# A change to a kernel

A Trainium2 kernel in Tile for eight cores. Each change is traced through the code before it is run; then its result is given, and at the end why.

## The inputs

From the reference program:

~~~python
D_MODEL = 2048
BATCH = 1
SEQ = 512
DEPTH = 1
EXPAND = 2
D_MIX = EXPAND * D_MODEL
W_CONV = D_MIX // 2
W_ATTN = D_MIX - W_CONV
HEAD_DIM = 128
N_HEADS = W_ATTN // HEAD_DIM
CONV_WIDTH = 31
Q_BLOCK = 128
LN_EPS = 1e-5
DN_ALPHA = (2.0 * DEPTH) ** 0.25
DN_BETA = (8.0 * DEPTH) ** -0.25
SPLIT_SIZES = (
    W_CONV,
    W_CONV,
    W_CONV,
    W_ATTN,
    W_ATTN,
    W_ATTN,
    N_HEADS,
    W_ATTN,
)
D_IN = sum(SPLIT_SIZES)
kernel_name = "hybrid_conformer_conv_fox_attn_deepnorm"
_drawn_inputs = setup_float32
def setup_float32(seed: int = 0) -> dict:
    key = jax.random.key(0)
    ks = jax.random.split(key, 12)
    x = jax.random.normal(ks[0], (BATCH, SEQ, D_MODEL), jnp.float32)
    w_in = jax.random.normal(ks[1], (D_MODEL, D_IN), jnp.float32) * D_MODEL ** -0.5
    b_small = 0.02 * jax.random.normal(ks[2], (D_IN,), jnp.float32)
    b_forget = 2.0 + 2.0 * jax.random.uniform(ks[3], (N_HEADS,), jnp.float32)
    f_off = sum(SPLIT_SIZES[:6])
    b_in = b_small.at[f_off:f_off + N_HEADS].set(b_forget)
    w_dw = jax.random.normal(ks[4], (CONV_WIDTH, W_CONV), jnp.float32) * CONV_WIDTH ** -0.5
    b_dw = 0.02 * jax.random.normal(ks[5], (W_CONV,), jnp.float32)
    g_conv_norm = 1.0 + 0.05 * jax.random.normal(ks[6], (W_CONV,), jnp.float32)
    b_conv_norm = 0.02 * jax.random.normal(ks[7], (W_CONV,), jnp.float32)
    w_out = jax.random.normal(ks[8], (D_MIX, D_MODEL), jnp.float32) * (D_MIX ** -0.5) * DN_BETA
    b_out = 0.02 * jax.random.normal(ks[9], (D_MODEL,), jnp.float32)
    g_post = 1.0 + 0.05 * jax.random.normal(ks[10], (D_MODEL,), jnp.float32)
    b_post = 0.02 * jax.random.normal(ks[11], (D_MODEL,), jnp.float32)
    return {"x": x, "w_in": w_in, "b_in": b_in, "w_dw": w_dw, "b_dw": b_dw,
            "g_conv_norm": g_conv_norm, "b_conv_norm": b_conv_norm,
            "w_out": w_out, "b_out": b_out, "g_post": g_post, "b_post": b_post}
def setup_float32(seed=0):
    import zlib
    import numpy as np
    out = dict(_drawn_inputs(seed))
    spreads = {}
    factors = {'b_dw': 8.0, 'g_conv_norm': 7.41, 'b_conv_norm': 28.145, 'b_out': 3.336, 'b_post': 2.912}
    for name, (base, spread) in spreads.items():
        noise = np.random.default_rng([zlib.crc32(name.encode()), seed]).standard_normal(out[name].shape)
        drawn = base * np.exp(spread * noise) if base else spread * noise
        out[name] = __import__('jax').numpy.asarray(drawn.astype(out[name].dtype))
    for name, factor in factors.items():
        out[name] = (out[name] * factor).astype(out[name].dtype)
    return out
def setup_inputs():
    return {k: jnp.asarray(v).astype(jnp.bfloat16) for k, v in setup_float32(0).items()}
~~~

## The kernel

This version passes the check below.

~~~python
import math
import concourse.bass as bass
from concourse.libnrt import PhysicalAddress, get_dma_mask_from_physical, logical_to_physical_core_id
from concourse import mybir
F32 = mybir.dt.float32
BF16 = mybir.dt.bfloat16
ALU = mybir.AluOpType
ACTF = mybir.ActivationFunctionType
AX = mybir.AxisListType
ENG = mybir.EngineType
GROUPS = [list(range(8))]
ALL = ("core_a", "core_b", "hbm")
D = 2048
S = 512
EPS = 1e-5
ALPHA = 2.0 ** 0.25
SCALE = 1.0 / math.sqrt(128.0)
NB = 5
NT = 31 - 4 * NB
def input_shard_spec():
    return {
        "w_dw": (None, ALL),
        "b_dw": (ALL,),
        "g_conv_norm": (ALL,),
        "b_conv_norm": (ALL,),
        "w_out": (None, ALL),
        "b_out": (ALL,),
    }
def kernel(tc, ins, outs):
    nc = tc.nc
    x, w_in, b_in = ins["x"], ins["w_in"], ins["b_in"]
    w_dw, w_out = ins["w_dw"], ins["w_out"]
    out = outs[0]
    x2 = x[0]
    with (
        tc.sbuf_pool(name="big", bufs=1) as big,
        tc.sbuf_pool(name="work", bufs=2) as work,
        tc.tile_pool(name="dram", bufs=1, space=bass.MemoryType.DRAM) as dpool,
        tc.psum_pool(name="ps", bufs=1) as ps,
    ):
        sched = tc.manual_schedule(engines={ENG.PE, ENG.Activation, ENG.DVE, ENG.Pool, ENG.SP})
        sched.__enter__()
        wu = big.tile([128, S], BF16, name="wu")
        nc.vector.memset(wu[:], 0.0)
        xT = big.tile([128, 16, S], BF16, name="xT", tag="B")
        def load_xT(r0, c):
            nc.sync.dma_start_transpose(out=xT[:, c * 4:c * 4 + 4, r0:r0 + 256],
                                        in_=x2[r0:r0 + 256, c * 512:c * 512 + 512])
        load_xT(0, 0)
        pid = nc.sync.partition_id()
        pidp = nc.gpsimd.partition_id()
        pida = nc.scalar.partition_id()
        ident = big.tile([128, 128], BF16, name="ident")
        nc.gpsimd.memset(ident[:], 0.0)
        nc.gpsimd.affine_select(out=ident[:], in_=ident[:], compare_op=ALU.not_equal, fill=1.0, base=0,
                                pattern=[[-1, 128]], channel_multiplier=1)
        negmask = big.tile([128, 128], BF16, name="negmask")
        nc.gpsimd.memset(negmask[:], 0.0)
        nc.gpsimd.affine_select(out=negmask[:], in_=negmask[:], compare_op=ALU.is_ge, fill=-1e30, base=0,
                                pattern=[[-1, 128]], channel_multiplier=1)
        tri = big.tile([128, 128], BF16, name="tri")
        nc.gpsimd.memset(tri[:], 1.0)
        nc.gpsimd.affine_select(out=tri[:], in_=tri[:], compare_op=ALU.is_ge, fill=0.0, base=0,
                                pattern=[[1, 128]], channel_multiplier=-1)
        onesb = big.tile([128, 128], BF16, name="onesb")
        nc.gpsimd.memset(onesb[:], 1.0)
        sel_conv = big.tile([31, 4, NB], BF16, name="sel_conv")
        nc.gpsimd.memset(sel_conv[:], 0.0)
        nc.gpsimd.affine_select(out=sel_conv[:], in_=sel_conv[:], compare_op=ALU.not_equal, fill=1.0, base=-30,
                                pattern=[[1, 4], [4, NB]], channel_multiplier=1)
        OFF = dict(gv=0, gg=2048, gc=4096, q=6144, k=8192, v=10240, ga=12304)
        w3 = w_in[:, :].rearrange("(k p) c -> p k c", p=128)
        W = {}
        def load_w(name, parts=2, eng=nc.sync, pid=pid, which=None):
            wd = 258 if name == "v" else 256
            if name not in W:
                W[name] = big.tile([128, 16, wd], BF16, name="w_" + name, tag="w", bufs=4)
            t = W[name]
            n = 16 // parts
            for j in which or range(parts):
                eng.dma_start(out=t[:, j * n:(j + 1) * n, 0:256],
                              in_=w3[:, j * n:(j + 1) * n, bass.ds(pid * 256 + OFF[name], 256)])
            if name == "v":
                nc.sync.dma_start(out=t[:, :, 256:258], in_=w3[:, :, bass.ds(pid * 2 + 12288, 2)])
        rows = big.tile([128, 256], BF16, name="rows")
        nc.vector.memset(rows[:], 0.0)
        wd_sb = big.tile([31, 256], BF16, name="wd_sb")
        bvf = big.tile([128, 258], BF16, name="bvf")
        bsec = b_in[0:12288].rearrange("(s c) -> s c", c=2048)
        nc.gpsimd.dma_start(out=rows[0:6, :], in_=bsec[:, bass.ds(pidp * 256, 256)])
        nc.gpsimd.dma_start(out=rows[6:7, :], in_=b_in[bass.ds(pidp * 256 + 12304, 256)].unsqueeze(0))
        for i, nm in enumerate(("b_dw", "g_conv_norm", "b_conv_norm")):
            nc.gpsimd.dma_start(out=rows[7 + i:8 + i, :], in_=ins[nm][:].unsqueeze(0))
        nc.gpsimd.dma_start(out=wd_sb[:], in_=w_dw[:, :])
        nc.gpsimd.dma_start(out=rows[10:10 + NT, :], in_=w_dw[0:NT, :])
        load_w("gg", 4, nc.scalar, pida, (0,))
        load_xT(256, 0)
        load_w("gv", 4, which=(0,))
        for c in range(1, 4):
            load_xT(0, c)
            load_w("gg", 4, which=(c,))
            load_xT(256, c)
            load_w("gv", 4, which=(c,))
        load_w("v", 4)
        nc.sync.dma_start(out=bvf[:, 0:256], in_=b_in[bass.ds(pid * 256 + 10240, 256)].partition_broadcast(128))
        nc.sync.dma_start(out=bvf[:, 256:258], in_=b_in[bass.ds(pid * 2 + 12288, 2)].partition_broadcast(128))
        load_w("q")
        wo = big.tile([128, 32, 256], BF16, name="wo")
        wo3 = w_out[:, :].rearrange("(k p) c -> p k c", p=128)
        pvec = big.tile([128, 3, 256], BF16, name="pvec")
        def mm_tile():
            return ps.tile([128, S], F32, name="mm", tag="mm", bufs=4)
        def s_tile():
            return ps.tile([128, S], F32, name="pS", tag="S", bufs=2)
        warm = s_tile()
        for _ in range(8):
            nc.tensor.matmul(warm[:], lhsT=wu[:, 0:128], rhs=wu[:], start=True, stop=True)
        pgg = [mm_tile() for _ in range(2)]
        pgv = [mm_tile() for _ in range(2)]
        def glu_mm(name, p, s0, s1, k0=0, k1=16):
            for kk in range(k0, k1):
                for ct in range(2):
                    nc.tensor.matmul(p[ct][:, s0:s1], lhsT=W[name][:, kk, ct * 128:(ct + 1) * 128],
                                     rhs=xT[:, kk, s0:s1], start=kk == 0 and s0 == 0, stop=kk == 15 and s1 == S)
        for c in range(4):
            glu_mm("gg", pgg, 0, 256, 4 * c, 4 * c + 4)
            glu_mm("gg", pgg, 256, 512, 4 * c, 4 * c + 4)
            if c < 3:
                glu_mm("gv", pgv, 0, 512, 4 * c, 4 * c + 4)
        colv = big.tile([128, 2, 10 + NT], F32, name="colv")
        hcol = big.tile([128, 2, 10 + NT], F32, name="hcol")
        qcol = big.tile([128, 2, 10 + NT], F32, name="qcol")
        def col_vectors():
            pc = ps.tile([128, 2, 128], BF16, name="pc", tag="sm", bufs=1)
            for ct in range(2):
                nc.tensor.transpose(pc[:, ct, :], rows[:, ct * 128:(ct + 1) * 128], ident[:])
            nc.vector.tensor_copy(colv[:], pc[:, :, 0:10 + NT])
            nc.vector.tensor_scalar(hcol[:], colv[:], 0.5, None, ALU.mult)
            nc.vector.tensor_scalar(qcol[:], colv[:], 0.25, None, ALU.mult)
        w4 = big.tile([128, 8 * NB], F32, name="w4")
        mask32 = big.tile([128, 32], F32, name="mask32")
        wst = big.tile([128, 8 * NB, 32], BF16, name="wst")
        def dw_weights():
            w4p = ps.tile([128, 8, NB], F32, name="w4p", tag="sm", bufs=1)
            for j in range(4):
                for g in range(8):
                    nc.tensor.matmul(w4p[32 * j:32 * j + 32, g, :], lhsT=wd_sb[:, 32 * g:32 * g + 32],
                                     rhs=sel_conv[:, j, :], start=True, stop=True, tile_position=(0, 32 * j))
            nc.vector.tensor_scalar(w4[:], w4p[:].rearrange("p a b -> p (a b)"), 0.5, None, ALU.mult)
            nc.vector.tensor_reduce(mask32[:], ident[:].rearrange("p (j c) -> p c j", j=4), AX.X, ALU.add)
        def proj_steps(name, ct, done):
            box = []
            def step(kk):
                if kk == 0:
                    box.append(mm_tile())
                p = box[0]
                nc.tensor.matmul(p[:], lhsT=W[name][:, kk, ct * 128:(ct + 1) * 128], rhs=xT[:, kk, :],
                                 start=kk == 0, stop=kk == 15)
                if kk == 15:
                    done(p)
            return [lambda kk=kk: step(kk) for kk in range(16)]
        def run(steps):
            for f in steps:
                f()
        u = big.tile([128, 2, 544], BF16, name="u")
        nc.gpsimd.memset(u[:, :, 0:32], 0.0)
        tg = []
        def glu_tanh():
            for ct in range(2):
                t = work.tile([128, S], F32, name="tg")
                nc.scalar.activation(t[:], pgg[ct][:], ACTF.Tanh, bias=hcol[:, ct, 1:2], scale=0.5)
                nc.vector.tensor_scalar(t[:], t[:], 1.0, None, ALU.add)
                tg.append(t)
        u_d = dpool.tile([256, 544], BF16, name="u_d")
        u4 = big.tile([128, 8, 540], BF16, name="u4", tag="U")
        col_vectors()
        glu_tanh()
        glu_mm("gv", pgv, 0, 512, 12, 14)
        dw_weights()
        glu_mm("gv", pgv, 0, 512, 14, 16)
        for ct in range(2):
            nc.vector.scalar_tensor_tensor(u[:, ct, 32:544], pgv[ct][:], colv[:, ct, 0:1], tg[ct][:], ALU.add, ALU.mult)
            nc.gpsimd.dma_start(out=u_d[ct * 128:(ct + 1) * 128, :], in_=u[:, ct, :])
        for j in range(4):
            nc.gpsimd.dma_start(out=u4[32 * j:32 * j + 32, :, :],
                                in_=u_d[:, 4 - j:544 - j].rearrange("(g c) s -> c g s", c=32))
        load_w("k", 2, nc.gpsimd, pidp)
        nc.gpsimd.dma_start(out=pvec[:, 0, :], in_=ins["b_out"][:].partition_broadcast(128))
        for i, nm in enumerate(("g_post", "b_post")):
            nc.gpsimd.dma_start(out=pvec[:, 1 + i, :], in_=ins[nm][bass.ds(pidp * 256, 256)].partition_broadcast(128))
        xr = big.tile([128, 3, 256], BF16, name="xr")
        nc.gpsimd.dma_start(out=xr[:], in_=x2[0:384, bass.ds(pidp * 256, 256)].rearrange("(t p) c -> p t c", p=128))
        xr3 = big.tile([64, 2, 256], BF16, name="xr3")
        nc.gpsimd.dma_start(out=xr3[:], in_=x2[384:512, bass.ds(pidp * 256, 256)].rearrange("(t p) c -> p t c", p=64))
        c_sb = big.tile([128, 2, S], F32, name="c_sb", tag="U2")
        taps = [(t, ct) for t in range(NT) for ct in range(2)]
        def conv_taps(n):
            for _ in range(n):
                t, ct = taps.pop(0)
                src, w = u[:, ct, 2 + t:2 + t + S], hcol[:, ct, 10 + t:11 + t]
                if t == 0:
                    nc.vector.tensor_scalar(c_sb[:, ct, :], src, w, colv[:, ct, 7:8], ALU.mult, ALU.add)
                else:
                    nc.vector.scalar_tensor_tensor(c_sb[:, ct, :], src, w, c_sb[:, ct, :], ALU.mult, ALU.add)
        conv_taps(2)
        sst = big.tile([128, 8], F32, name="sst")
        srecv = big.tile([128, 8, 8], F32, name="srecv")
        y = {}
        yg = {}
        yga = big.tile([128, 2, 8, S], BF16, name="yga")
        ygc = big.tile([128, 2, 8, S], BF16, name="ygc")
        for i, nm in enumerate(("a0", "a1", "c0", "c1")):
            y[nm] = big.tile([128, S], BF16, name="y_" + nm)
            yg[nm] = (yga, ygc)[i // 2][:, i % 2]
        nc.gpsimd.tensor_tensor(wst[:], w4[:].unsqueeze(2).to_broadcast([128, 8 * NB, 32]),
                                    mask32[:].unsqueeze(1).to_broadcast([128, 8 * NB, 32]), ALU.mult)
        cctx = tc.collective(replica_groups=GROUPS, shared_outs=[srecv[:], yga[:], ygc[:]], sems=7, stream="y")
        cc = cctx.__enter__()
        vS = big.tile([128, 4, 256], BF16, name="vS")
        fl = big.tile([128, 2, 4], F32, name="fl")
        for st in range(4):
            p = mm_tile()
            for kk in range(16):
                nc.tensor.matmul(p[:, 0:258], lhsT=xT[:, kk, st * 128:(st + 1) * 128], rhs=W["v"][:, kk, :],
                                 start=kk == 0, stop=kk == 15)
            nc.vector.tensor_tensor(vS[:, st, :], p[:, 0:256], bvf[:, 0:256], ALU.add)
            nc.vector.tensor_tensor(fl[:, :, st], p[:, 256:258], bvf[:, 256:258], ALU.add)
            if st < 3:
                conv_taps((2, 2, 3)[st])
        fa = big.tile([128, 8], F32, name="fa")
        fl2 = fl[:].rearrange("p h t -> p (h t)")
        nc.vector.scalar_tensor_tensor(fa[:], fl2, -1.0, fl2, ALU.mult, ALU.max)
        nc.scalar.activation(fa[:], fa[:], ACTF.Exp, scale=-1.0)
        nc.scalar.activation(fa[:], fa[:], ACTF.Ln, bias=1.0)
        conv_taps(2)
        lf = big.tile([128, 8], F32, name="lf")
        nc.vector.scalar_tensor_tensor(lf[:], fl2, 0.0, fa[:], ALU.min, ALU.subtract)
        lsp = big.tile([128, 3, 8], BF16, name="lsp")
        for i in range(3):
            nc.vector.tensor_copy(lsp[:, i, :], lf[:])
            if i < 2:
                nc.vector.tensor_tensor(lf[:], lf[:], lsp[:, i, :], ALU.subtract)
        qT = big.tile([128, 2, S], BF16, name="qT")
        kT = big.tile([128, 2, S], BF16, name="kT")
        qb0 = big.tile([128, 1], F32, name="qb0")
        nc.vector.tensor_scalar(qb0[:], colv[:, 0, 3:4], SCALE, None, ALU.mult)
        def q_done(h):
            if h == 0:
                return lambda p: nc.scalar.activation(qT[:, 0, :], p[:], ACTF.Identity, bias=qb0[:], scale=SCALE)
            return lambda p: nc.vector.tensor_scalar(qT[:, h, :], p[:], colv[:, h, 3:4], SCALE, ALU.add, ALU.mult)
        def k_done(h):
            if h == 0:
                return lambda p: nc.scalar.activation(kT[:, 0, :], p[:], ACTF.Identity, bias=colv[:, 0, 4:5], scale=1.0)
            return lambda p: nc.vector.tensor_scalar(kT[:, h, :], p[:], colv[:, h, 4:5], None, ALU.add)
        run(proj_steps("q", 0, q_done(0)))
        pcum = ps.tile([128, 24], F32, name="pcum", tag="sm", bufs=1)
        nc.tensor.matmul(pcum[:], lhsT=tri[:], rhs=lsp[:].rearrange("p i x -> p (i x)"), start=True, stop=False)
        lsv = lsp[:].rearrange("p i (h t) -> p (i h) t", t=4)
        for t in range(3):
            nc.tensor.matmul(pcum[:].rearrange("p (x t) -> p x t", t=4)[:, :, t + 1:4], lhsT=onesb[:],
                             rhs=lsv[:, :, t:t + 1].to_broadcast([128, 6, 3 - t]), start=False, stop=t == 2)
        cumr = big.tile([128, 8], F32, name="cumr")
        nc.vector.tensor_reduce(cumr[:], pcum[:].rearrange("p (i x) -> p x i", i=3), AX.X, ALU.add)
        cum_d = dpool.tile([8, 128], F32, name="cum_d")
        nc.sync.dma_start(out=cum_d[:, :].rearrange("a b -> b a"), in_=cumr[:])
        cumb = big.tile([128, 2, S], F32, name="cumb", tag="K")
        nc.sync.dma_start(out=cumb[:].rearrange("p h s -> p (h s)"),
                          in_=cum_d[:, :].rearrange("a b -> (a b)").partition_broadcast(128))
        load_w("ga", 8)
        load_w("gc", 8)
        conv_taps(len(taps))
        run(proj_steps("k", 0, k_done(0)))
        cumd = big.tile([128, 2, S], F32, name="cumd", tag="CD")
        for h in range(2):
            nc.gpsimd.tensor_tensor(cumd[:, h, :].rearrange("p (t k) -> p t k", t=4),
                                    cumb[:, h, :].rearrange("p (t k) -> p t k", t=4),
                                    negmask[:].unsqueeze(1).to_broadcast([128, 4, 128]), ALU.subtract)
        cbq = big.tile([128, 4, S], BF16, name="cbq", tag="C")
        cq = cbq[:, 2:4]
        for ct in range(2):
            p = mm_tile()
            for b in range(NB):
                for g4 in range(4):
                    g = ct * 4 + g4
                    nc.tensor.matmul(p[32 * g4:32 * g4 + 32, :], lhsT=wst[:, g * NB + b, :],
                                     rhs=u4[:, g, 28 - 4 * b:28 - 4 * b + S], start=b == 0, stop=b == NB - 1,
                                     tile_position=(0, 32 * g4))
            nc.vector.tensor_tensor(c_sb[:, ct, :], p[:], c_sb[:, ct, :], ALU.add)
            nc.scalar.activation(cq[:, ct, :], c_sb[:, ct, :], ACTF.Square)
        nc.vector.tensor_tensor(cbq[:, 0, :], c_sb[:, 0, :], c_sb[:, 1, :], ALU.add)
        nc.vector.tensor_tensor(cbq[:, 1, :], cq[:, 0, :], cq[:, 1, :], ALU.add)
        tres = big.tile([128, 3, 256], F32, name="tres")
        tres3 = big.tile([64, 2, 256], F32, name="tres3")
        G = {}
        held = {}
        def gate_done(name, ct):
            def f(p):
                held[name, ct] = p
            return f
        def gate_a(ct):
            t = work.tile([128, S], F32, name="tg")
            nc.scalar.activation(t[:], held["ga", ct][:], ACTF.Tanh, bias=hcol[:, ct, 6:7], scale=0.5)
            if ct == 0:
                zb = work.tile([128, S], F32, name="vb")
                nc.scalar.activation(zb[:], held["ga", ct][:], ACTF.Identity, bias=colv[:, ct, 6:7], scale=1.0)
                G["z"] = zb
            G[ct] = t
        def gate_b():
            g = big.tile([128, S], F32, name="g_ga0", tag="m3")
            nc.vector.scalar_tensor_tensor(g[:], G[0][:], 1.0, G["z"][:], ALU.add, ALU.mult)
            G[0] = g
        SEND = dict(a0=1, c0=2, a1=3, c1=4)
        def send_y(nm, lo=0, hi=S):
            sem = cc.sems[SEND[nm] + (2 if lo else 0)]
            inc = cc.remote_dma_broadcast_einops(yg[nm][:, :, lo:hi], y[nm][:, lo:hi], remote_sem=sem,
                                                 repeat="R p s -> S p R s")
            cc.wait_inc(sem, inc, acquire=[yg[nm][:, :, lo:hi]])
        fill = proj_steps("q", 1, q_done(1)) + proj_steps("k", 1, k_done(1))
        for ct in range(2):
            for nm in ("ga", "gc"):
                fill += proj_steps(nm, ct, gate_done(nm, ct))
        def fl_(n):
            for _ in range(n):
                if fill:
                    fill.pop(0)()
        def conv_stats():
            p = ps.tile([128, 8], F32, name="pst", tag="sm", bufs=1)
            for i in range(2):
                for st in range(4):
                    nc.tensor.matmul(p[:, i * 4 + st:i * 4 + st + 1], lhsT=cbq[:, i, st * 128:(st + 1) * 128],
                                     rhs=onesb[:, 0:1], start=True, stop=True)
            nc.vector.tensor_copy(sst[:], p[:])
        cn = {}
        mr = big.tile([128, 2, 4], F32, name="mr")
        mr_d = dpool.tile([8, 128], F32, name="mr_d")
        mb = big.tile([128, 2, S], F32, name="mb", tag="m0")
        def conv_moments():
            tot, lo, e2 = (big.tile([128, w], F32, name=nm) for nm, w in (("ctot", 8), ("clo", 4), ("ce2", 4)))
            nc.vector.tensor_reduce(tot[:], srecv[:].rearrange("p r j -> p j r"), AX.X, ALU.add)
            nc.vector.tensor_scalar(mr[:, 0, :], tot[:, 0:4], 1.0 / D, None, ALU.mult)
            nc.vector.tensor_scalar(e2[:], tot[:, 4:8], 1.0 / D, None, ALU.mult)
            nc.vector.tensor_tensor(lo[:], mr[:, 0, :], mr[:, 0, :], ALU.mult)
            nc.vector.tensor_tensor(e2[:], e2[:], lo[:], ALU.subtract)
            nc.vector.tensor_scalar(e2[:], e2[:], 0.0, EPS, ALU.max, ALU.add)
            nc.scalar.activation(e2[:], e2[:], ACTF.Sqrt)
            nc.vector.reciprocal(mr[:, 1, :], e2[:])
            nc.sync.dma_start(out=mr_d[:, :].rearrange("a b -> b a"), in_=mr[:].rearrange("p a b -> p (a b)"))
            nc.sync.dma_start(out=mb[:].rearrange("p a s -> p (a s)"),
                              in_=mr_d[:, :].rearrange("a b -> (a b)").partition_broadcast(128))
            for j in (3, 2, 1, 0):
                nc.sync.dma_start(out=wo[:, j * 8:(j + 1) * 8, :], in_=wo3[:, j * 8:(j + 1) * 8, :])
        def conv_norm_a():
            for ct in range(2):
                d = c_sb[:, ct, :]
                nc.gpsimd.tensor_tensor(d, d, mb[:, 0, :], ALU.subtract)
                nc.gpsimd.tensor_tensor(d, d, mb[:, 1, :], ALU.mult)
        def conv_norm_b(ct):
            d = c_sb[:, ct, :]
            t = work.tile([128, S], F32, name="tg")
            nc.scalar.activation(t[:], d, ACTF.Tanh, bias=hcol[:, ct, 9:10], scale=hcol[:, ct, 8:9])
            nc.gpsimd.tensor_scalar(d, d, qcol[:, ct, 8:9], qcol[:, ct, 9:10], ALU.mult, ALU.add)
            cn[ct] = t
        def conv_norm_c(ct):
            t2 = big.tile([128, S], F32, name=f"cn{ct}")
            nc.vector.scalar_tensor_tensor(t2[:], cn[ct][:], 1.0, c_sb[:, ct, :], ALU.add, ALU.mult)
            cn[ct] = t2
        def y_conv(ct):
            p = held["gc", ct]
            t = work.tile([128, S], F32, name="tg")
            nc.scalar.activation(t[:], p[:], ACTF.Tanh, bias=hcol[:, ct, 2:3], scale=0.5)
            w = work.tile([128, S], F32, name="vb")
            nc.vector.scalar_tensor_tensor(w[:], p[:], colv[:, ct, 2:3], cn[ct][:], ALU.add, ALU.mult)
            for lo, hi in ((0, 256), (256, 512)) if ct else ((0, 512),):
                nc.vector.scalar_tensor_tensor(y[f"c{ct}"][:, lo:hi], t[:, lo:hi], 1.0, w[:, lo:hi], ALU.add, ALU.mult)
                send_y(f"c{ct}", lo, hi)
        st_ = {}
        def att_s(h, qb):
            nk = (qb + 1) * 128
            p = ps.tile([128, S], F32, name="pS", tag="S", bufs=2)
            k0 = nk - 128
            nc.tensor.matmul(p[:, 0:nk], lhsT=qT[:, h, k0:nk], rhs=kT[:, h, 0:nk], start=True, stop=True)
            lg = work.tile([128, S], F32, name="lg")
            if qb:
                nc.vector.tensor_tensor(lg[:, 0:k0], p[:, 0:k0], cumb[:, h, 0:k0], ALU.subtract)
            nc.vector.tensor_tensor(lg[:, k0:nk], p[:, k0:nk], cumd[:, h, k0:nk], ALU.subtract)
            mx = work.tile([128, 1], F32, name="mx")
            nc.vector.tensor_reduce(mx[:], lg[:, 0:nk], AX.X, ALU.max, negate=True)
            st_[h, qb] = (lg, mx)
        def att_e(h, qb):
            nk = (qb + 1) * 128
            lg, mx = st_[h, qb]
            pe = work.tile([128, S], BF16, name="pe", bufs=3)
            rs = work.tile([128, 1], F32, name="rs", bufs=3)
            nc.scalar.activation(pe[:, 0:nk], lg[:, 0:nk], ACTF.Exp, bias=mx[:], scale=1.0, accum_out=rs[:])
            st_[h, qb] = (pe, rs)
        def att_n(h, qb):
            nk = (qb + 1) * 128
            pe, rs = st_[h, qb]
            nc.vector.reciprocal(rs[:], rs[:])
            nc.vector.tensor_scalar(pe[:, 0:nk], pe[:, 0:nk], rs[:], 0.5, ALU.mult, ALU.mult)
        def att_pt(h, qb):
            pe, _ = st_[h, qb]
            pt = ps.tile([128, 8, 128], BF16, name="pt", tag="tr", bufs=1)
            for kb in range(qb + 1):
                nc.tensor.transpose(pt[:, kb, :], pe[:, kb * 128:(kb + 1) * 128], ident[:])
            pts = work.tile([128, 4, 128], BF16, name="pts")
            nc.scalar.copy(pts[:, 0:qb + 1, :], pt[:, 0:qb + 1, :])
            st_[h, qb] = pts
        po = {}
        def att_pv(h, qb):
            nk = (qb + 1) * 128
            if qb == 0:
                po[h] = mm_tile()
            pts = st_[h, qb]
            for kb in range(qb + 1):
                nc.tensor.matmul(po[h][:, qb * 128:nk], lhsT=vS[:, kb, h * 128:(h + 1) * 128], rhs=pts[:, kb, :],
                                 start=kb == 0, stop=kb == qb)
        def y_attn0():
            nc.vector.tensor_tensor(y["a0"][:], po[0][:], G[0][:], ALU.mult)
            send_y("a0")
        def y_attn1(lo, hi):
            if lo == 0:
                G["w"] = work.tile([128, S], F32, name="vb")
            w = G["w"]
            nc.vector.tensor_copy(w[:, lo:hi], po[1][:, lo:hi])
            nc.vector.scalar_tensor_tensor(w[:, lo:hi], held["ga", 1][:, lo:hi], colv[:, 1, 6:7], w[:, lo:hi], ALU.add,
                                           ALU.mult)
            nc.vector.scalar_tensor_tensor(y["a1"][:, lo:hi], G[1][:, lo:hi], 1.0, w[:, lo:hi], ALU.add, ALU.mult)
            send_y("a1", lo, hi)
        fl_(12)
        conv_stats()
        inc = cc.remote_dma_broadcast_einops(srecv[:], sst[:], remote_sem=cc.sems[0], repeat="R p j -> S p R j")
        cc.wait_inc(cc.sems[0], inc, acquire=[srecv[:]])
        nc.gpsimd.tensor_scalar(tres[:], xr[:], ALPHA, None, ALU.mult)
        nc.gpsimd.tensor_tensor(tres[:], tres[:], pvec[:, 0, :].unsqueeze(1).to_broadcast([128, 3, 256]), ALU.add)
        nc.gpsimd.tensor_scalar(tres3[:], xr3[:], ALPHA, None, ALU.mult)
        nc.gpsimd.tensor_tensor(tres3[:], tres3[:], pvec[0:64, 0, :].unsqueeze(1).to_broadcast([64, 2, 256]), ALU.add)
        SEQ = [(h, qb) for h in range(2) for qb in range(4)]
        fl_(4)
        att_s(0, 0)
        conv_moments()
        att_e(0, 0)
        fl_(4)
        att_s(0, 1)
        att_n(0, 0)
        att_e(0, 1)
        fl_(4)
        extra = {
            4: (lambda: conv_norm_b(0),),
            5: (lambda: conv_norm_c(0), lambda: conv_norm_b(1), lambda: gate_a(0)),
            6: (gate_b, y_attn0),
            7: (lambda: y_conv(0),),
            8: (lambda: conv_norm_c(1),),
            9: (lambda: gate_a(1),),
        }
        for i in range(2, 10):
            n = 7 if i < 3 else 5 if i < 4 else 4
            if i < 8:
                att_s(*SEQ[i])
            if i - 1 < 8:
                att_n(*SEQ[i - 1])
            fl_(n)
            att_pt(*SEQ[i - 2])
            if i == 2:
                conv_norm_a()
            if i < 8:
                att_e(*SEQ[i])
            fl_(n)
            for f in extra.get(i, ()):
                f()
            att_pv(*SEQ[i - 2])
        y_attn1(0, 256)
        y_attn1(256, 512)
        fl_(200)
        y_conv(1)
        cctx.__exit__(None, None, None)
        dummy = work.tile([1, 1], F32, name="dummy")
        nc.scalar.activation(dummy[:], y["c1"][0:1, 0:1], ACTF.Square)
        nc.scalar.activation(dummy[:], dummy[:], ACTF.Sqrt)
        KBASE = dict(a0=16, a1=17, c0=0, c1=1)
        op = {}
        def out_part(st, nm, lo=0, hi=8):
            if st not in op:
                op[st] = s_tile() if st < 2 else mm_tile()
            for R in range(lo, hi):
                nc.tensor.matmul(op[st][:, 0:256], lhsT=yg[nm][:, R, st * 128:(st + 1) * 128],
                                 rhs=wo[:, KBASE[nm] + 2 * R, :], start=nm == "a0" and R == 0,
                                 stop=nm == "c1" and R == 7)
        def out_part3(a, nm):
            if (3, a) not in op:
                op[3, a] = mm_tile()
            r0 = 384 + 64 * a
            for R in range(8):
                for h in range(2):
                    nc.tensor.matmul(op[3, a][64 * h:64 * h + 64, 0:128], lhsT=yg[nm][:, R, r0:r0 + 64],
                                     rhs=wo[:, KBASE[nm] + 2 * R, h * 128:h * 128 + 128],
                                     start=nm == "a0" and R == 0, stop=nm == "c1" and R == 7,
                                     tile_position=(0, 64 * h))
        finB = big.tile([128, 3, 8, 256], BF16, name="finB", tag="B")
        finC = big.tile([64, 2, 8, 256], BF16, name="finC")
        strecv = {st: big.tile([128, 8, 2] if st < 3 else [64, 8, 4], F32, name=f"strecv{st}")[:] for st in range(5)}
        stats = big.tile([128, 3, 2], F32, name="stats")
        stat3 = [big.tile([64, 4], F32, name=f"stat3{a}") for a in range(2)]
        res = {st: big.tile([128, 256], F32, name=f"res{st}")[:] for st in range(3)}
        res.update({3 + a: big.tile([64, 256], F32, name=f"res{3 + a}")[:] for a in range(2)})
        fin = {st: finB[:, st] for st in range(3)}
        fin.update({3 + a: finC[:, a] for a in range(2)})
        rows_of = {0: (0, 128), 1: (128, 256), 2: (256, 384), 3: (384, 448), 4: (448, 512)}
        tctx = tc.collective(replica_groups=GROUPS, shared_outs=[*strecv.values(), finB[:], finC[:]], sems=11, stream="t")
        ct_ = tctx.__enter__()
        def tail_a(st, mid=None):
            sq = work.tile([128, 256], F32, name="sq")
            if st < 3:
                nc.vector.scalar_tensor_tensor(res[st], op[st][:, 0:256], 1.0, tres[:, st, :], ALU.mult, ALU.add,
                                               accum_out=stats[:, st, 0:1])
                nc.scalar.activation(sq[:], res[st], ACTF.Square, scale=math.sqrt(D), accum_out=stats[:, st, 1:2])
                return
            a = st - 3
            for h in range(2):
                r = res[st][:, h * 128:h * 128 + 128]
                nc.vector.scalar_tensor_tensor(r, op[3, a][64 * h:64 * h + 64, 0:128], 1.0,
                                               tres3[:, a, h * 128:h * 128 + 128], ALU.mult, ALU.add,
                                               accum_out=stat3[a][:, h:1 + h])
                if h == 0:
                    nc.scalar.activation(sq[0:64, 0:128], r, ACTF.Square, scale=math.sqrt(D),
                                         accum_out=stat3[a][:, 2 + h:3 + h])
                else:
                    if mid:
                        mid()
                    nc.vector.scalar_tensor_tensor(sq[0:64, 128:256], r, float(D), r, ALU.mult, ALU.mult,
                                                   accum_out=stat3[a][:, 2 + h:3 + h])
        def tail_b(st):
            inc = ct_.remote_dma_broadcast_einops(strecv[st], stats[:, st, :] if st < 3 else stat3[st - 3][:],
                                                  remote_sem=ct_.sems[st], repeat="R p j -> S p R j")
            ct_.wait_inc(ct_.sems[st], inc, acquire=[strecv[st]])
        def norm(st):
            n = 128 if st < 3 else 64
            tot, rstd, mu, ex2 = (big.tile([128, w], F32, name=f"{nm}{st}")[0:n]
                                  for nm, w in (("tot", 2), ("rstd", 1), ("mu", 1), ("ex2", 1)))
            if st < 3:
                nc.vector.tensor_reduce(tot, strecv[st].rearrange("p r j -> p j r"), AX.X, ALU.add)
            else:
                nc.vector.tensor_reduce(tot, strecv[st].rearrange("p r (j h) -> p j r h", h=2), AX.XY, ALU.add)
            yield
            nc.vector.tensor_scalar(mu, tot[:, 0:1], 1.0 / D, None, ALU.mult)
            nc.vector.tensor_scalar(ex2, tot[:, 1:2], 1.0 / (D * D), EPS, ALU.mult, ALU.add)
            yield
            nc.vector.scalar_tensor_tensor(rstd, tot[:, 0:1], tot[:, 0:1], tot[:, 1:2], ALU.mult, ALU.min)
            nc.scalar.activation(rstd, rstd, ACTF.Sqrt, bias=ex2, scale=-1.0 / (D * D))
            yield
            nc.vector.scalar_tensor_tensor(res[st], res[st], mu, pvec[0:n, 1, :], ALU.subtract, ALU.mult)
            yield
            nc.vector.reciprocal(rstd, rstd)
            yield
            for c in (slice(0, 248), slice(248, 256)) if st == 1 else (slice(0, 256),):
                nc.vector.scalar_tensor_tensor(fin[st][:, 0, c], res[st][:, c], rstd, pvec[0:n, 2, c], ALU.mult, ALU.add)
                yield
        sent = []
        def tail_d(st):
            sem, src = ct_.sems[5 + st], fin[st][:, 0, :]
            lo, hi = rows_of[st]
            sent.append(src)
            for arm in tc.SwitchCoreId([ENG.Pool, ENG.SP], n=128):
                rank = arm.logical % 8
                phys0 = logical_to_physical_core_id(arm.logical - rank, arm.node_id_4, trn_type="TRN2")
                pa = PhysicalAddress.from_phys(phys0)
                if rank == 0:
                    total = 0
                    for r2 in range(1, 8):
                        ph = logical_to_physical_core_id(arm.logical + r2, arm.node_id_4, trn_type="TRN2")
                        total += bin(get_dma_mask_from_physical(ph, phys0)).count("1")
                    ct_.wait_inc(sem, total, acquire=[fin[st][:, 1:8, :]])
                    nc.sync.dma_start(out=out[0, lo:hi, :], in_=fin[st].rearrange("p r c -> p (r c)"))
                else:
                    mask = get_dma_mask_from_physical(arm.pa.phys, phys0)
                    ct_.remote_dma(fin[st][:, rank, :], src, remote_sem=sem, pid=pa.pnc, routing_id=pa.rid,
                                   dma_engine_mask=mask, local_sem=ct_.sems[10])
                    if st == 4:
                        ct_.wait_inc(ct_.sems[10], bin(mask).count("1") * len(sent), acquire_for_writing=sent,
                                     block_collective=True)
        def step(g, n=1):
            for _ in range(n):
                next(g)
        ORD = ("a0", "c0", "a1", "c1")
        for nm in ORD[:3]:
            for st in (0, 1):
                out_part(st, nm)
        out_part(2, "a0", 0, 2)
        for st in (0, 1):
            out_part(st, "c1")
            tail_a(st)
            tail_b(st)
        out_part(2, "a0", 2, 8)
        for nm in ORD[1:]:
            out_part(2, nm)
        n0, n1, n2, n3, n4 = (norm(st) for st in range(5))
        step(n0, 5)
        step(n1, 3)
        step(n0)
        tail_d(0)
        step(n1, 3)
        tail_a(2)
        tail_b(2)
        for nm in ORD:
            out_part3(0, nm)
        step(n2, 3)
        tail_a(3, lambda: step(n1))
        tail_d(1)
        tail_b(3)
        step(n2, 3)
        tail_d(2)
        for nm in ORD:
            out_part3(1, nm)
        step(n3, 2)
        tail_a(4, lambda: step(n3))
        tail_b(4)
        step(n3, 3)
        tail_d(3)
        step(n4, 6)
        tail_d(4)
        tctx.__exit__(None, None, None)
        sched.__exit__(None, None, None)
~~~

## The check

Each version is built for the chip and then run in the instruction-level simulator with its race detector on. The run must end, and the outputs must be finite and agree with the reference within bounds. A version can fail by a data race, a semaphore race, a deadlock, NaN or inf, wrong values, a read of memory that it has not written, or a refusal by the build. The simulator fills memory that was never written with NaN and refuses most reads of bytes that still belong to an earlier tile. Tile gives a tile its slot at its first write; tiles of one tag take their slots in the order in which the code first writes them, while other ready work may be reordered; a deadlock over slots is found when the kernel is built.

## Change 1, to the kernel above

~~~diff
--- before.py
+++ after.py
@@ -316,9 +316,8 @@
                                                  repeat="R p s -> S p R s")
             cc.wait_inc(sem, inc, acquire=[yg[nm][:, :, lo:hi]])
         fill = proj_steps("q", 1, q_done(1)) + proj_steps("k", 1, k_done(1))
-        for ct in range(2):
-            for nm in ("ga", "gc"):
-                fill += proj_steps(nm, ct, gate_done(nm, ct))
+        for nm, ct in (("ga", 0), ("gc", 0), ("gc", 1), ("ga", 1)):
+            fill += proj_steps(nm, ct, gate_done(nm, ct))
         def fl_(n):
             for _ in range(n):
                 if fill:
@@ -370,9 +369,8 @@
             nc.scalar.activation(t[:], p[:], ACTF.Tanh, bias=hcol[:, ct, 2:3], scale=0.5)
             w = work.tile([128, S], F32, name="vb")
             nc.vector.scalar_tensor_tensor(w[:], p[:], colv[:, ct, 2:3], cn[ct][:], ALU.add, ALU.mult)
-            for lo, hi in ((0, 256), (256, 512)) if ct else ((0, 512),):
-                nc.vector.scalar_tensor_tensor(y[f"c{ct}"][:, lo:hi], t[:, lo:hi], 1.0, w[:, lo:hi], ALU.add, ALU.mult)
-                send_y(f"c{ct}", lo, hi)
+            nc.vector.scalar_tensor_tensor(y[f"c{ct}"][:], t[:], 1.0, w[:], ALU.add, ALU.mult)
+            send_y(f"c{ct}")
         st_ = {}
         def att_s(h, qb):
             nk = (qb + 1) * 128
@@ -448,9 +446,9 @@
         extra = {
             4: (lambda: conv_norm_b(0),),
             5: (lambda: conv_norm_c(0), lambda: conv_norm_b(1), lambda: gate_a(0)),
-            6: (gate_b, y_attn0),
-            7: (lambda: y_conv(0),),
-            8: (lambda: conv_norm_c(1),),
+            6: (lambda: y_conv(0), gate_b, y_attn0),
+            7: (lambda: conv_norm_c(1),),
+            8: (lambda: y_conv(1),),
             9: (lambda: gate_a(1),),
         }
         for i in range(2, 10):
@@ -459,24 +457,23 @@
                 att_s(*SEQ[i])
             if i - 1 < 8:
                 att_n(*SEQ[i - 1])
-            fl_(n)
+            fl_(n + 3 if i == 2 else n)
             att_pt(*SEQ[i - 2])
             if i == 2:
                 conv_norm_a()
             if i < 8:
                 att_e(*SEQ[i])
-            fl_(n)
+            fl_(n - 3 if i == 2 else n)
             for f in extra.get(i, ()):
                 f()
             att_pv(*SEQ[i - 2])
         y_attn1(0, 256)
         y_attn1(256, 512)
-        fl_(200)
-        y_conv(1)
         cctx.__exit__(None, None, None)
         dummy = work.tile([1, 1], F32, name="dummy")
-        nc.scalar.activation(dummy[:], y["c1"][0:1, 0:1], ACTF.Square)
+        nc.scalar.activation(dummy[:], y["a1"][0:1, 511:512], ACTF.Square)
         nc.scalar.activation(dummy[:], dummy[:], ACTF.Sqrt)
+        ORD = ("c0", "a0", "c1", "a1")
         KBASE = dict(a0=16, a1=17, c0=0, c1=1)
         op = {}
         def out_part(st, nm, lo=0, hi=8):
@@ -484,8 +481,8 @@
                 op[st] = s_tile() if st < 2 else mm_tile()
             for R in range(lo, hi):
                 nc.tensor.matmul(op[st][:, 0:256], lhsT=yg[nm][:, R, st * 128:(st + 1) * 128],
-                                 rhs=wo[:, KBASE[nm] + 2 * R, :], start=nm == "a0" and R == 0,
-                                 stop=nm == "c1" and R == 7)
+                                 rhs=wo[:, KBASE[nm] + 2 * R, :], start=nm == ORD[0] and R == 0,
+                                 stop=nm == ORD[3] and R == 7)
         def out_part3(a, nm):
             if (3, a) not in op:
                 op[3, a] = mm_tile()
@@ -494,7 +491,7 @@
                 for h in range(2):
                     nc.tensor.matmul(op[3, a][64 * h:64 * h + 64, 0:128], lhsT=yg[nm][:, R, r0:r0 + 64],
                                      rhs=wo[:, KBASE[nm] + 2 * R, h * 128:h * 128 + 128],
-                                     start=nm == "a0" and R == 0, stop=nm == "c1" and R == 7,
+                                     start=nm == ORD[0] and R == 0, stop=nm == ORD[3] and R == 7,
                                      tile_position=(0, 64 * h))
         finB = big.tile([128, 3, 8, 256], BF16, name="finB", tag="B")
         finC = big.tile([64, 2, 8, 256], BF16, name="finC")
@@ -581,16 +578,15 @@
         def step(g, n=1):
             for _ in range(n):
                 next(g)
-        ORD = ("a0", "c0", "a1", "c1")
         for nm in ORD[:3]:
             for st in (0, 1):
                 out_part(st, nm)
-        out_part(2, "a0", 0, 2)
+        out_part(2, ORD[0], 0, 2)
         for st in (0, 1):
-            out_part(st, "c1")
+            out_part(st, ORD[3])
             tail_a(st)
             tail_b(st)
-        out_part(2, "a0", 2, 8)
+        out_part(2, ORD[0], 2, 8)
         for nm in ORD[1:]:
             out_part(2, nm)
         n0, n1, n2, n3, n4 = (norm(st) for st in range(5))
~~~

### Trace

1. Hunks, in order.
 - `fill`: order becomes q1, k1, ga0, gc0, gc1, ga1; PSUM tag "mm" (4 slots).
 - `y_conv`: c1 is sent whole; sems[4] is used, sems[6] no longer.
 - `extra`: y_conv(0) moves from 7 to 6, in front of gate_b; conv_norm_c(1) from 8 to 7; y_conv(1) from after the loop to 8. Work tags "tg" and "vb" (2 slots each).
 - `fl_`: at i == 2, 7+7 becomes 10+4; `fl_(200)` and the trailing y_conv(1) go.
 - Dummy read: y["c1"] becomes y["a1"][0:1, 511:512].
 - ORD moves up as c0, a0, c1, a1; start/stop in `out_part` and `out_part3` use it.

2. Does the fill list run out without `fl_(200)`? It holds 6 × 16 = 96 steps. Before the loop: 12+4+4+4 = 24. i=2 gives 14 (38), i=3 gives 10 (48), i=4..9 give 8 each (96). The last ga1 step is issued in the second `fl_` of i=9, before `gate_a(1)` in that iteration's extras, so `held["ga", 1]` exists.

3. Is each `held` entry set before use? ga0 is steps 32..47, finished by i=3, read at i=5. gc0 is 48..63, finished in i=5 (56..63), read by y_conv(0) at i=6. gc1 is 64..79, finished in i=7 (72..79), read at i=8. All dictionary lookups succeed at trace time.

4. Do the "mm" slots fit? First writes run q1, k1, ga0 (first `fl_` of i=2), po0 (end of i=2), gc0 (i=4), gc1 (i=6), po1 (end of i=6), ga1 (i=8). At gc1 the live tiles are at most po0 and gc0, since gate_a(0) at i=5 has read ga0. At po1, gc1 alone is certainly live, because the i=6 extras read gc0 and po0. At ga1, gc1 and po1 are live. Four banks suffice in code order.

5. Work tag "tg", 2 slots. Writers are the glu_tanh pair, `conv_norm_b`, `gate_a` and `y_conv`, all `work.tile([128, S], F32, name="tg")` under the variable `t`, so either way of naming the tag shares it. The glu pair is read out by the u writes long before. By hand:
 - i=4: conv_norm_b(0) writes T0, kept in cn[0].
 - i=5: conv_norm_c(0) reads T0 for the last time. conv_norm_b(1) writes T1, kept in cn[1]. gate_a(0) writes T2, kept in G[0].
 - Live after i=5: T1 and T2, so both slots are full.

6. Before the change, i=6 opened with gate_b, whose `G[0][:], 1.0, G["z"][:]` is the last read of T2, so y_conv(0) at i=7 found a slot. After it, i=6 opens with y_conv(0). Its `nc.scalar.activation(t[:], p[:], ACTF.Tanh, ...)` is the first write of T3 and needs a third slot.

7. Who could free one? T1's last reader is `conv_norm_c(1)`, on VectorE, now at i=7. T2's last reader is gate_b, on VectorE, next in the i=6 tuple. Both stand behind y_conv(0) in the code.

8. Does VectorE reach either without T3? y_conv(0) puts two instructions there: the first writes w from p and cn[0] and can run; the second, `y["c0"][:], t[:], 1.0, w[:]`, reads T3. gate_b comes next on that queue. T3's write waits for gate_b, gate_b waits behind the y write, and the y write waits for T3. The Trainium skill states VectorE is a strict FIFO, so a queue in this order cannot step past the blocked read.

9. Could gate_b be issued ahead? It is ready: T2 and zb come from ScalarE in i=5, and g_ga0 has its own slot. But the kernel enters `tc.manual_schedule(engines={ENG.PE, ENG.Activation, ENG.DVE, ENG.Pool, ENG.SP})`, which names VectorE, and reads as keeping its instructions in code order. Only a reordering there would break the cycle; its inner behaviour is not printed. The suspicion stands.

10. "vb": zb is live at i=6, y_conv(0)'s w takes the second slot, gate_b frees zb. y_conv(1)'s w at i=8 and y_attn1's G["w"] follow freed slots. No shortage.

11. Remaining places. c1's w and t at i=8 read cn[1], made by conv_norm_c(1) at i=7. Semaphores: a0=1, c0=2, a1=3 and 5, c1=4, each used by one broadcast. ygc[:, 1] is received as one whole piece matching its acquire. The dummy's column 511 is written by y_attn1(256, 512). In `out_part`, the first group is now c0 with R == 0 and the last a1 with R == 7, and the loops iterate ORD in that order; `out_part(2, ORD[0], 0, 2)` starts it. ORD is bound before use.

12. One fault is found: a third "tg" tile is asked for while conv_norm_b(1) and gate_a(0) still hold both slots, and both releasing reads lie behind its own consumer on VectorE. With code order kept on that engine this is certain on every run, and the build should find the cycle. The forecast is a deadlock; the residual doubt is whether the scheduler may pull gate_b forward.

Verdict before the run: it deadlocks (chance of passing: 7 in 100).

### Result

The version deadlocked.

~~~text
concourse.bass_interp.DeadlockException: Deadlock detected!
Tile tg_858 (needed by I-859, InstActivation from kernel.py::369) is waiting for a slot of tag 'tg' (without tag= or offset=, a tile's tag is its name) of pool 'work' (bufs=2); all of that tag's slots are held by tg_822, tg_825.
If the tiles on a line above must be live at the same time, raise bufs= for their tag or give some of them another tag.
Core 0, ins I-861, InstTensorScalarPtr from kernel.py::371 deadlocked waiting for instruction I-859, InstActivation from kernel.py::369 to complete in instruction I-861
Core 0, ins I-862, InstTensorScalarPtr from kernel.py::372 deadlocked waiting for instruction I-859, InstActivation from kernel.py::369 to complete in instruction I-862
Core 0, ins I-862, InstTensorScalarPtr from kernel.py::372 deadlocked waiting for instruction I-861, InstTensorScalarPtr from kernel.py::371 to complete in instruction I-862
Core 0, ins I-863, InstRemoteDMABroadcastHostgenTriggerAnt from kernel.py::315 deadlocked waiting for instruction I-862, InstTensorScalarPtr from kernel.py::372 to complete in instruction I-863
Core 0, ins I-864, InstRemoteWaitInc from kernel.py::317 deadlocked waiting for instruction I-863, InstRemoteDMABroadcastHostgenTriggerAnt from kernel.py::315 to complete in instruction I-864
Core 0, ins I-866, InstTensorScalarPtr from kernel.py::310 deadlocked waiting for instruction I-862, InstTensorScalarPtr from kernel.py::372 to start in instruction I-866
Core 0, ins I-867, InstTensorTensor from kernel.py::417 deadlocked waiting for instruction I-866, InstTensorScalarPtr from kernel.py::310 to complete in instruction I-867
Core 0, ins I-868, InstRemoteDMABroadcastHostgenTriggerAnt from kernel.py::315 deadlocked waiting for instruction I-867, InstTensorTensor from kernel.py::417 to complete in instruction I-868
[cut]
~~~

## Trying a fix

Step 12 found this fault. tg_858 (I-859, line 369) is y_conv(0)'s `t`; holders tg_822 and tg_825 match T1 and T2. I-866 (line 310, gate_b) waits for I-862, which waits for I-859. gate_b must come first, still leaving c0's send ahead of a0's.

~~~diff
--- before.py
+++ after.py
@@ -447,5 +447,5 @@
             4: (lambda: conv_norm_b(0),),
             5: (lambda: conv_norm_c(0), lambda: conv_norm_b(1), lambda: gate_a(0)),
-            6: (lambda: y_conv(0), gate_b, y_attn0),
+            6: (gate_b, lambda: y_conv(0), y_attn0),
             7: (lambda: conv_norm_c(1),),
             8: (lambda: y_conv(1),),
~~~

With gate_b first, the last read of gate_a(0)'s "tg" tile precedes y_conv(0)'s request, so at most two stay live; conv_norm_c(1) at 7 frees the other before y_conv(1) at 8. "vb" eases too, since zb is read before w. No tile is added, and "mm" holds at most four. The remaining risk is a second fault hidden by the deadlock, in the new send order or the unused sems[6]; both look harmless. Chance of passing: 90 in 100.

The patched version passed the check.

The run confirms that the version builds and passes with `gate_b` first; the patched version was not run on a chip. It cures the fault. It gives up only the place of y_conv(0) in front of `gate_b`; c0 is still sent at i=6, ahead of a0. The pass also bears out that the unused sems[6] does no harm; `sems=7` could be tidied. The edit stands alone, so this run tests it.

## Why change 1 failed

The deciding rule is in the message and in the code's order under `manual_schedule`: a third tile of a tag with two slots waits for a last read, and that read must not stand behind the new tile's consumer on the same engine.

Before the change `gate_b` opened i=6 and y_conv(0) came at i=7, so the freeing read was always issued first. By the check's description a deadlock over slots is found when the kernel is built, so the failing version's output values were not compared.

On a chip. The build stops while the instructions are being ordered, so no program exists and nothing reaches a chip.

The trace in hindsight. The forecast was right and so was the cause, which the patched version's pass bears out. Steps 5 to 7 decided it, with the order of `gate_b` behind the y write in step 8. Step 9 left open whether the scheduler pulls `gate_b` forward; the line in which I-866 waits for I-862 "to start" settles that it did not. Step 8 is false where it says that the w write "can run": the message has I-861 waiting for I-859, which reads the same PSUM tile `p` from ScalarE. This adds to the block and leaves the verdict as it was. Step 11 is false where it says that c1's `t` reads cn[1]: the activation that writes `t` reads only `p` and `hcol`, and only the `w` write reads cn[1]. This changes nothing in the verdict either.

To carry over. When a call that writes a new tile of a small shared tag is moved forward under a manual schedule, list the tiles of that tag still live there. If they fill the tag's slots, check that the last read that frees one does not itself wait for the new tile's write, whether through its data or because it stands behind that write or a consumer of the new tile on an engine kept in code order.
